# A change to a kernel

A Trainium2 kernel in raw Bass. Each change is traced through the code before it is run; then its result is given, and at the end why.

## The inputs

From the reference program:

~~~python
D_MODEL = 2048
BATCH = 1
SEQ = 256
DEPTH = 1
CHUNK = 64
Q_BLOCK = 128
MIX_WIDTH = D_MODEL
DIFF_HEADS = 4
DIFF_QK_DIM = 128
DIFF_V_DIM = 2 * DIFF_QK_DIM
DIFF_WIDTH = DIFF_HEADS * DIFF_V_DIM
GMLP_CHUNK = 128
GMLP_GROUPS = 8
GMLP_GROUP_DIM = 128
GMLP_WIDTH = GMLP_GROUPS * GMLP_GROUP_DIM
IN_DIM = 3 * DIFF_HEADS * 2 * DIFF_QK_DIM // 2 * 2 // 2 * 1 + 0
IN_DIM = 2 * (DIFF_HEADS * 2 * DIFF_QK_DIM) + DIFF_WIDTH + 2 * GMLP_WIDTH
NUM_BUCKETS = 32
MAX_DISTANCE = 128
FFN_HIDDEN = ((8 * D_MODEL // 3 + 255) // 256) * 256
PLE_DIM = 256
EPS = 1e-6
NEG_INF = -1e30
N_META = 16
POOL_WIDTH = D_MODEL
POOL_WINDOWS = (2, 4, 8, 16)
N_POOL_GROUPS = len(POOL_WINDOWS)
POOL_GROUP = POOL_WIDTH // N_POOL_GROUPS
CONV_WIDTH = D_MODEL
CONV_K = 3
N_BRANCHES = 2
FFN_HIDDEN_2 = ((8 * D_MODEL // 3 + 255) // 256) * 256
IN_PROJ_WIDTH = POOL_WIDTH + 3 * CONV_WIDTH + N_BRANCHES * D_MODEL
_drawn_inputs = setup_inputs
def setup_inputs(seed=0):
    out = dict(first_inputs(seed))
    for name, value in second_inputs(seed + 1).items():
        if name != "x":
            out[name + "_2"] = value
    return out
def setup_inputs(seed=0):
    import zlib
    import numpy as np
    out = dict(_drawn_inputs(seed))
    spreads = {}
    factors = {'lambda_k1': 2.957,
     'lambda_q2': 2.884,
     'gmlp_ln_b': 7.168,
     'norm_mix_g_2': 2.977,
     'b_gate_2': 8.0,
     'pool_scale_2': 30.933,
     'norm_ffn_g_2': 14.984,
     'norm_final_g_2': 7.719}
    for name, (base, spread) in spreads.items():
        noise = np.random.default_rng([zlib.crc32(name.encode()), seed]).standard_normal(out[name].shape)
        drawn = base * np.exp(spread * noise) if base else spread * noise
        out[name] = __import__('jax').numpy.asarray(drawn.astype(out[name].dtype))
    for name, factor in factors.items():
        out[name] = (out[name] * factor).astype(out[name].dtype)
    return out
~~~

## The kernel

This version passes the check below. Parts that the changes do not touch are left out, as marked.

~~~python
import math
from contextlib import ExitStack
import numpy as np
import concourse.bass as bass
from concourse import mybir
ALU = mybir.AluOpType
ACT = mybir.ActivationFunctionType
AXX = mybir.AxisListType.X
F32 = mybir.dt.float32
F32R = mybir.dt.float32r
P = 128
D = 2048
T = 256
META = 16
TM = META + T
KT = D // P
GC = 512
MT = GC // P
HID = 5632
HEADS = 4
CHUNK = 64
EPS = 1e-6
QSCALE = 128 ** -0.5
LAM_INIT = 0.8 - 0.6 * math.exp(-0.3 * 0)
NEG = -1e30
LINE = 512
WINDOWS = (2, 4, 8, 16)
VT0 = META - 2
BROW = 576
TV = TM - VT0
RAWS = 4
RING = 4
AHEAD = 3
LEFT = 1280
# ... lines 35 to 38 left out
    def __init__(self, name, turns, kinds, pieces, reads, loads, peel=0):
        self.name, self.turns, self.kinds, self.pieces = name, turns, kinds, pieces
        self.reads = reads
        self.loads = loads
        self.peel = peel
        self.per_turn = pieces * len(kinds)
def schedule():
    s = []
    def add(*a, **k):
        s.append(Segment(*a, **k))
    def pair(w, col, row=0):
        return [(w, row, col, 2 * GC), (w, row, col + GC, 2 * GC)]
# ... lines 51 to 77 left out
def ffn(add, name, n, gate, up, down, kinds, layout):
    src = n - 4
    for c, groups in enumerate((4, 4, 3)):
        first = 4 * GC * c
        add(f"{name}_up{c}", groups, ["gate", "up"], 8, ("A", "halves", src),
            [(gate[0], 0, gate[1] + first, GC), (up[0], 0, up[1] + first, GC)], peel=0 if c else 1)
        add(f"{name}_down{c}", 2, [kinds[c]] * 2, 2 * groups, ("B", layout, n),
            [(down, first, 0, 2 * GC), (down, first, GC, 2 * GC)], peel=2 if c == 2 else 0)
        n += groups
    return n + 4 if kinds[2] == "res_gate" else n
PER = {
# ... lines 89 to 93 left out
MORE = {"res_ffn": 2, "res_ffn2": 2, "part": 1, "res_gate": 1, "gate": 1, "up": 1, "plgate": 3, "ga": 1, "gbr": 1,
        "cg": 1, "cb": 1, "cout": 1, "u2": 2, "cv": 0}
SQUARED = {"res_ffn", "res_ffn2", "plgate"}
SIDE = {
    ("v", 0): ["token_squares"], ("v", 2): ["token_rstd"], ("v", 4): ["lines"], ("v", 6): ["row_rstd"],
    ("v", 7): ["read_bias"], ("v", 8): ["turn_ws"], ("v", 9): ["meta_rstd"],
    ("v", 11): ["lambda"],
    ("u", 13): ["spatial"], ("u", 15): ["gate_mix", "settle"], ("out", 3): ["turn_p"], ("out", 7): ["settle"],
    ("f1_up0", 6): ["ffn_rstd"], ("f1_up0", 7): ["settle"],
    ("plup", 3): ["split_meta"], ("ga", 6): ["double_rstd"], ("ga", 7): ["settle"],
    ("f2_up0", 3): ["turn_h0"], ("f2_up0", 5): ["settle"], ("f2_up0", 6): ["ffn_rstd"], ("f2_up0", 7): ["settle"],
    ("f2_up0", 11): ["turn_h1"], ("f2_up0", 15): ["settle"],
}
for _head in range(HEADS):
    for _step, _at in (("scores", 0), ("turn", 4), ("pv", 5), ("head_norm", 7)):
        _n = 1 + 6 * _head + _at
        SIDE.setdefault(("g", _n) if _n < 16 else ("u", _n - 16), []).append((_step, _head))
SIDE.setdefault(("u", 0), []).append("layer_norm")
class Tally:
    def __init__(self, sem):
        self.sem, self.n, self.turn, self.per = sem, 0, None, 0
    def mark(self, ins):
        ins.then_inc(self.sem, 1)
        self.n += 1
    def skip(self, k=1):
        self.n += k
    def now(self):
        return self.n if self.turn is None else self.turn * self.per + self.n
# ... lines 122 to 139 left out
def bass_two_blocks(nc, ins, out):
    SEGS, TOTAL = schedule()
    with ExitStack() as ctx:
        def sem(name):
            return ctx.enter_context(nc.semaphore(name))
        def sb(name, shape, dt=F32):
            return ctx.enter_context(nc.sbuf_tensor(name, shape, dt))
        def overlay(**shapes):
            with ExitStack() as own:
                return [own.enter_context(nc.sbuf_tensor(n, s[0], s[1])) if isinstance(s, tuple) else
                        own.enter_context(nc.sbuf_tensor(n, s, F32)) for n, s in shapes.items()]
# ... lines 151 to 153 left out
        A = sb("A", [P, KT, 2 * T], F32R)
        line, _, = overlay(line=[P, HEADS, LINE], pad_line=[P, 1])
        _, ln_rows = overlay(pad_ln=[P, 4 * BROW], ln_rows=[P, 2, 1024])
        _, qk = overlay(pad_qk=[P, 8 * BROW], qk=[P, 16, T])
        _, xtok = overlay(pad_x=[P, 8 * BROW], xtok=[P, 2, D])
        B = sb("B", [P, KT, BROW], F32R)
        h = sb("h", [P, KT, T])
        pb_copy = sb("pb_copy", [P, MT, T])
        work = sb("work", [P, MT, T])
        ident = sb("ident", [P, P])
        ones = sb("ones", [P, P])
        vec1 = sb("vec1", [P, V1N])
        vec2 = sb("vec2", [P, V2N])
        small = sb("small", [P, 64])
        r_row = sb("r_row", [P, TM])
        r_fin = sb("r_fin", [P, T])
        sumsq = sb("sumsq", [P, 2, T])
        tiny = sb("tiny", [P, 2, TM])
        rstd_meta = sb("rstd_meta", [P, META])
        metaT = sb("metaT", [P, KT, META])
        p_in = sb("p_in", [P, 2, T])
        V, U, Gt, bias, wsT, bs_row, probs, probsT = overlay(
            V=[P, 2, 1024], U=[P, 8, T], Gt=[P, 2, 1024], bias=[P, HEADS, T], wsT=[P, 8, P], bs_row=[P, 8, P],
            probs=[P, 2, 3 * P], probsT=[P, 3 * P])
        o_head = work[:, 0:2, :]
# ... lines 179 to 182 left out
        silu_s, UP, PT = overlay(silu_s=[P, MT, T], UP=[P, KT, T], PT=([P, 2, 2 * T], F32R))
        G1, G2 = overlay(G1=[P, KT, T], G2=[P, KT, T])
# ... lines 185 to 188 left out
        ps = ctx.enter_context(nc.psum_tensor("ps", [P, 8, 512], F32))
        skew = nc.dram_tensor("skewed_lines", [HEADS, P, LINE + 1], F32, kind="Internal").ap()
# ... lines 191 to 196 left out
        to_act, to_dve = sem("to_act"), sem("to_dve")
        v_to_pe, s_to_pe, pe_done = sem("v_to_pe"), sem("s_to_pe"), sem("pe_done")
        consts_set, vecs_landed, early_landed = sem("consts_set"), sem("vecs_landed"), sem("early_landed")
        gmlp_normed = sem("gmlp_normed")
# ... lines 201 to 203 left out
        skew_written, bias_landed, late_landed, stored = (
            sem("skew_written"), sem("bias_landed"), sem("late_landed"), sem("stored"))
        NVECS, NEARLY = 9, 9
        block = ctx.enter_context(nc.Block())
        def gain(name, k):
            v, at = (vec1, V1[name]) if name in V1 else (vec2, V2[name])
            return v[:, bass.ds(k + at, 1)]
        def row_of(r, n):
            return r.unsqueeze(1).to_broadcast([P, n, r.shape[1]])
        def some(buf, k, n, a, b):
            return buf[:, bass.ds(k, n), a:b]
        def by_token(x):
            return x.rearrange("p k t -> p t k")
        R = r_row[:, META:TM]
        V8 = V[:, :, :].rearrange("p a (k t) -> p (a k) t", t=T)
        o_sq = tiny[:, :, 0:T]
# ... lines 220 to 232 left out
            def small_loads():
                sp.dma_start(relb_in[:, :], ins["rel_bias"]).then_inc(early_landed, 16)
                sp.dma_start(onehot[:, :], ins["bucket_onehot"]).then_inc(early_landed, 16)
                sp.dma_start(ws_in[:, :, :], ins["gmlp_ws"][0].rearrange("g i j -> i g j")).then_inc(early_landed, 16)
                sp.dma_start(meta_in[:, :], ins["meta_tokens_2"]).then_inc(early_landed, 16)
                for j, name in enumerate(("lambda_q1", "lambda_k1", "lambda_q2", "lambda_k2")):
                    sp.dma_start(lamv[:, j, :], ins[name].to_broadcast([P, P])).then_inc(early_landed, 16)
                sp.dma_start(p_in[:, :, :], ins["p"][0, 0].rearrange("(a p) d -> p a d", p=P)).then_inc(early_landed, 16)
            def weights(name):
                w = ins[name]
                if name == "pool_w_2":
                    return w.rearrange("g (k p) n -> p (g k) n", p=P)
                return (w[0] if len(w.shape) == 3 else w).rearrange("(k p) n -> p k n", p=P)
# ... lines 246 to 271 left out
        PLUP = next(s for s in SEGS if s.name == "plup")
        def landed(n):
            extra = [sum(16 for u in range(2) if (PLUP.p0 // 2 + u) % RAWS == s) for s in range(RAWS)]
            first = PLUP.p0 // 2
            slot = n % RAWS
            return 16 * (n // RAWS + 1) + (extra[slot] if n >= first else 0)
        @block.gpsimd
        def _(pool):
            pool.memset(ident[:, :], 0.0).then_inc(consts_set, 1)
            pool.memset(ones[:, :], 1.0).then_inc(consts_set, 1)
            pool.wait_ge(consts_set, 2)
            pool.affine_select(out=ident[:, :], in_=ident[:, :], compare_op=ALU.not_equal, fill=1.0,
                               base=0, pattern=[[-1, P]], channel_multiplier=1).then_inc(consts_set, 1)
        def first_tile(seg, turn, g):
            if seg.kinds == ["gate", "up"]:
                return turn * MT
            if "cv" in seg.kinds:
                return turn * 2 * MT + g // 3 * MT
            return (turn * len(seg.kinds) + g) * MT
        def walk(eng, tallies, split, evacuate, side, last):
            at = {"split": AHEAD}
            for seg in SEGS:
                def run(turn, t):
                    base = seg.p0 + (t or 0) * seg.per_turn
                    def split_to(end):
                        while at["split"] < end:
                            n = turn * seg.per_turn + seg.p0 + at["split"]
                            if not isinstance(n, int) or n < TOTAL:
                                split(n, base + at["split"])
                            at["split"] += 1
                    for g, kind in enumerate(seg.kinds):
                        G = turn * len(seg.kinds) + seg.g0 + g
# ... lines 304 to 308 left out
                                def more():
                                    left[0] -= 1
                                    split_to(at["split"] + 1)
# ... lines 312 to 326 left out
        def _(act):
            asked, given, ready = Tally(to_act), Tally(to_dve), Tally(act_ready)
            own, pe_out, pe_in = Tally(s_step), Tally(pe_done), Tally(s_to_pe)
            def wait(tally):
                act.wait_ge(tally.sem, tally.now())
            def wait_alone(tally):
                act.wait_ge(tally.sem, tally.now())
                act.nop(nofuse=True)
            def split(n, slot):
                raw_slot = slot // 2 % RAWS
                if isinstance(n, int):
                    act.wait_ge(raw_landed[raw_slot], landed(n // 2))
                elif slot % 2 == 0 or slot < AHEAD:
                    act.wait_ge(raw_landed[raw_slot], turn_landed(n, slot))
                if not isinstance(n, int) or n >= RING:
                    act.wait_ge(pieces_used, n - RING + 1)
                act.activation(hi[:, slot % RING], raw[:, raw_slot, 2 * (slot % 2):2 * (slot % 2) + 2, :],
                               ACT.Copy).then_inc(hi_ready, 1)
            def turn_landed(n, slot):
                s = slot % (2 * RAWS)
                late = 16 * sum((PLUP.p0 // 2 + u) % RAWS == s // 2 for u in range(2)) if slot > PLUP.p0 else 0
                return (n - s) * (16 // (2 * RAWS)) + 16 + late
            before = [None]
            def copy_second(kind, G, end, b0):
                act.wait_ge(pieces_used, end)
                act.wait_ge(psum_free, G)
                if SQUARED & {kind, before[0]}:
                    wait(ready)
                before[0] = kind
                act.activation(pb_copy[:, :, :], ps[:, b0:b0 + 4, T:2 * T], ACT.Copy).then_inc(copied, 1)
            def high_parts(buf, k, a, src, name, n=MT):
                for i in range(n):
                    last = act.activation(buf[:, bass.ds(k + i, 1), a:a + T], src(i), ACT.Copy, scale=gain(name, k + i))
                return last
            def evacuate(kind, G, end, b0, gi, k, more):
# ... lines 362 to 365 left out
                if kind == "g":
                    act.wait_ge(psum_free, G + 1)
                    x = Gt[:, :, gi * GC:(gi + 1) * GC]
                    given.mark(act.activation(x, x, ACT.Gelu_apprx_tanh))
                    return
                if kind == "u":
                    act.wait_ge(psum_free, G + 1)
                    x = U[:, k:k + 4, :]
                    given.mark(act.activation(x, x, ACT.Gelu_apprx_tanh))
                    return
                if kind == "u2":
                    more()
# ... lines 378 to 381 left out
                    ready.skip()
                    return
                if kind == "tlast":
                    act.preload_act_table_set("natural_log_exp_and_others")
                    if isinstance(gi, int) and gi == MT - 1:
                        return
                    act.wait_ge(psum_free, G + 1)
# ... lines 389 to 410 left out
                elif kind == "gate":
                    asked.skip()
                    wait_alone(asked)
                    given.mark(act.activation(silu_s[:, :, :], work[:, :, :], ACT.Silu))
                elif kind in ("up", "cb", "cout"):
                    asked.skip()
                    wait_alone(asked)
                    given.mark(act.activation(some(A if kind == "cb" else B, k, 4, 0, T), work[:, :, :], ACT.Copy))
                    ready.skip()
                elif kind == "plgate":
                    act.wait_ge(psum_free, G + 1)
                    given.mark(act.activation(pb_copy[:, :, :], work[:, :, :], ACT.Sigmoid))
                    more()
                    asked.skip()
                    wait_alone(asked)
# ... lines 426 to 432 left out
                elif kind in ("ga", "gbr"):
                    asked.skip()
                    wait_alone(asked)
                    for i in range(MT):
                        last = act.activation((G1 if kind == "ga" else G2)[:, bass.ds(k + i, 1), :], work[:, i:i + 1, :],
                                              ACT.Sigmoid, bias=gain("bgate", k + i + (0 if kind == "ga" else KT)))
                    given.mark(last)
                else:
                    raise ValueError(kind)
            def rsqrt_start(var, mid, r):
                act.preload_act_table_set("natural_log_exp_and_others")
                asked.skip()
                wait(asked)
                own.mark(act.activation(mid, var, ACT.Ln))
                wait(own)
                given.mark(act.activation(r, mid, ACT.Exp, scale=-0.5))
            def side(step, G, more):
# ... lines 450 to 461 left out
                elif step == "lines":
# ... lines 463 to 465 left out
                    pe_in.mark(act.activation(line[:, 2:4, :], ps[:, 6:8, :], ACT.Copy))
                    wait(pe_in)
                    act.dma_start(skew[:, :, 0:LINE].rearrange("h p c -> p h c"), line[:, :, :]).then_inc(skew_written, 16)
                elif step == "row_rstd":
# ... lines 470 to 488 left out
                    asked.skip()
                    wait(asked)
                    given.mark(act.activation(small[:, 8:10], small[:, 6:8], ACT.Exp))
                elif step == "layer_norm":
                    rsqrt_start(small[:, 30:32], small[:, 34:36], small[:, 32:34])
                    more()
                    more()
                elif step == "spatial":
                    pe_out.skip(2)
                elif step == "gate_mix":
# ... lines 499 to 505 left out
                elif step == "turn_p":
                    pe_out.skip()
                    wait(pe_out)
                    act.activation(PT[:, :, 0:T], ps[:, 4 * ((G + 1) % 2), :].rearrange("p (k t) -> p k t", k=2), ACT.Copy).then_inc(to_dve, 1)
                    given.skip()
                elif step == "split_meta":
# ... lines 512 to 533 left out
                else:
                    name, hd = step
                    if name == "scores":
                        pe_out.skip()
                        more()
                        act.preload_act_table_set("natural_log_exp_and_others")
                        asked.skip()
                        wait(asked)
                        for blk, (a, b) in enumerate(((0, P), (P, 3 * P))):
# ... lines 543 to 547 left out
                    elif name == "turn":
                        pe_out.skip()
                        wait(pe_out)
                        pe_in.mark(act.activation(probsT[:, :], ps[:, 6, 0:3 * P], ACT.Copy))
                    elif name == "pv":
                        pe_out.skip()
                        asked.skip()
                        wait(asked)
                        pe_in.mark(act.activation(o_sq[:, :, :], o_head[:, :, :], ACT.Square))
                    elif name == "head_norm":
                        pe_out.skip()
                        more()
                        rsqrt_start(tiny[:, 0, 0:T], tiny[:, 1, 0:T], r_fin[:, :])
                        asked.skip()
                        wait(asked)
                        for i in range(2):
                            last = act.activation(B[:, 2 * hd + i, 0:T], o_head[:, i, :], ACT.Copy, scale=small[:, 20 + i:21 + i])
                        given.mark(last)
                        if hd % 2:
                            ready.skip()
# ... lines 568 to 577 left out
            def last():
                for a in range(2):
                    asked.skip()
                    wait(asked)
                    given.mark(act.activation(pb_copy[:, 2 * a:2 * a + 2, :], HT[:, a, D - GC:D].rearrange("p (a b) -> p a b", a=2),
                                              ACT.Square, accum_out=small[:, 43 + 4 * a:44 + 4 * a]))
                    rsqrt_start(small[:, 36 + a:37 + a], small[:, 38 + a:39 + a], r_tok[:, a:a + 1])
                    asked.skip()
                    wait(asked)
                    own.mark(act.activation(HT[:, a, LEFT:D], HT[:, a, LEFT:D], ACT.Copy, scale=r_tok[:, a:a + 1]))
                    wait(own)
                    act.dma_start(out[0, a * P:(a + 1) * P, LEFT:D], HT[:, a, LEFT:D]).then_inc(stored, 16)
            walk(act, {1: asked, 2: given, 3: ready}, split, evacuate, side, last)
        @block.vector
        def _(dve):
            own, asked, given, ready = Tally(v_step), Tally(to_act), Tally(to_dve), Tally(act_ready)
            pe_out, pe_in, second = Tally(pe_done), Tally(v_to_pe), Tally(copied)
            def wait(tally):
                dve.wait_ge(tally.sem, tally.now())
            def step(ins):
                own.mark(ins)
                wait(own)
            def hand(ins):
                asked.mark(ins)
            def split(n, slot):
                dve.wait_ge(hi_ready, n + 1)
                if not isinstance(n, int) or n >= RING:
                    dve.wait_ge(pieces_used, n - RING + 1)
                dve.tensor_tensor(lo[:, slot % RING], raw[:, slot // 2 % RAWS, 2 * (slot % 2):2 * (slot % 2) + 2, :],
                                  hi[:, slot % RING], ALU.subtract).then_inc(lo_ready, 1)
            def add_halves(G, b0, to):
                second.skip()
                wait(second)
                wait(given)
                wait(ready)
                dve.tensor_tensor(to, ps[:, b0:b0 + 4, 0:T], pb_copy[:, :, :], ALU.add).then_inc(psum_free, 1)
                dve.wait_ge(psum_free, G + 1)
            def low_parts(buf, k, a, src, name, n=MT):
                for i in range(n):
                    last = dve.scalar_tensor_tensor(out=buf[:, bass.ds(k + i, 1), a + (T if a == 0 else TM):a + (T if a == 0 else TM) + T],
                                                    in0=src(i), scalar=gain(name, k + i), in1=buf[:, bass.ds(k + i, 1), a:a + T],
                                                    op0=ALU.mult, op1=ALU.subtract)
                return last
            def add_squares(src, row):
                step(dve.tensor_reduce(tiny[:, row, 0:T], by_token(src), AXX, ALU.add))
                step(dve.tensor_tensor(sumsq[:, row, :], sumsq[:, row, :], tiny[:, row, 0:T], ALU.add))
            def evacuate(kind, G, end, b0, gi, k, more):
# ... lines 625 to 731 left out
                elif kind in ("cv", "cg"):
                    dve.wait_ge(pieces_used, end)
                    to = cvv if kind == "cv" else cvg
                    dve.tensor_tensor(to[:, :, :], ps[:, b0:b0 + 4, 0:TV], row_of(r_row[:, VT0:TM], MT), ALU.mult).then_inc(psum_free, 1)
                    if kind == "cg":
                        dve.wait_ge(psum_free, G + 1)
# ... lines 738 to 759 left out
            def times_gain(gi):
                dve.wait_ge(late_landed, 64)
                x = HT[:, :, bass.ds(gi * GC, GC)]
                dve.tensor_tensor(x, x, row_of(gfin_row[:, bass.ds(gi * GC, GC)], 2), ALU.mult)
            def finish_split(buf, k):
                given.skip()
                wait(given)
                ready.mark(dve.tensor_tensor(some(buf, k, 4, T, 2 * T), work[:, :, :], some(buf, k, 4, 0, T), ALU.subtract))
            def rsqrt(var, mid, r, src, scale, meanwhile=lambda: None):
                hand(dve.tensor_scalar(var, src, scale, EPS, ALU.mult, ALU.add))
                dve.wait_ge(to_act, asked.now())
                meanwhile()
                given.skip()
                wait(given)
                step(dve.tensor_tensor(mid, r, r, ALU.mult))
                step(dve.scalar_tensor_tensor(out=mid, in0=mid, scalar=-0.5, in1=var, op0=ALU.mult, op1=ALU.mult))
                return dve.scalar_tensor_tensor(out=r, in0=mid, scalar=1.5, in1=r, op0=ALU.add, op1=ALU.mult)
            def side(what, G, more):
# ... lines 778 to 788 left out
                elif what == "row_rstd":
# ... lines 790 to 794 left out
                    pe_in.mark(dve.tensor_copy(R, ps[:, 3, 0:T]))
                    wait(pe_in)
                elif what == "read_bias":
                    dve.wait_ge(bias_landed, 16)
# ... lines 799 to 820 left out
                    step(dve.tensor_tensor(small[:, 10:11], small[:, 9:10], small[:, 8:9], ALU.subtract))
                    step(dve.tensor_scalar(small[:, 11:12], small[:, 10:11], -LAM_INIT, None, ALU.add))
                    step(dve.tensor_scalar(small[:, 20:22], vec1[:, V1["subln"]:V1["subln"] + 2], 1.0 - LAM_INIT, None, ALU.mult))
                elif what == "layer_norm":
                    wait(given)
                    stats = r_fin[:, :]
                    for a in range(2):
                        for b in range(2):
                            last = dve.bn_stats(stats[:, 12 * a + 6 * b:12 * a + 6 * b + 6], Gt[:, a, b * GC:(b + 1) * GC])
                        step(last)
                    for a in range(2):
                        last = dve.bn_aggr(small[:, 26 + 2 * a:28 + 2 * a], stats[:, 12 * a:12 * a + 12])
                    step(last)
                    step(rsqrt(small[:, 30:32], small[:, 34:36], small[:, 32:34], small[:, 27:31:2], 1.0))
                    dve.wait_ge(late_landed, 48)
                    for a in range(2):
                        last = dve.tensor_scalar(Gt[:, a, :], Gt[:, a, :], small[:, 26 + 2 * a:27 + 2 * a], small[:, 32 + a:33 + a],
                                                 ALU.subtract, ALU.mult)
                    step(last)
                    more()
                    step(dve.tensor_tensor(Gt[:, :, :], Gt[:, :, :], row_of(ln_rows[:, 0, :], 2), ALU.mult))
                    more()
                    dve.tensor_tensor(Gt[:, :, :], Gt[:, :, :], row_of(ln_rows[:, 1, :], 2), ALU.add).then_inc(gmlp_normed, 1)
                elif what == "spatial":
                    for c in range(2):
                        pe_out.skip()
                        wait(pe_out)
# ... lines 848 to 852 left out
                elif what == "gate_mix":
                    wait(pe_in)
                    wait(given)
                    for c in range(2):
# ... lines 857 to 878 left out
                elif what == "ffn_rstd":
# ... lines 880 to 882 left out
                    step(rsqrt(tiny[:, 0, 0:T], tiny[:, 1, 0:T], R, ps[:, b, 0:T], 1.0 / D,
                               lambda: pe_in.mark(dve.memset(sumsq[:, :, :], 0.0))))
                    wait(pe_in)
                elif what == "double_rstd":
                    b = 4 * ((G + 1) % 2)
                    pe_out.skip()
                    wait(pe_out)
                    step(rsqrt(tiny[:, 0, 0:T], tiny[:, 1, 0:T], r_fin[:, :], ps[:, b, 0:T], 1.0 / D,
                               lambda: pe_in.mark(dve.tensor_copy(sumsq[:, 1, :], ps[:, b, T:2 * T]))))
                    wait(pe_in)
                    step(dve.tensor_tensor(tiny[:, 0, 0:T], r_fin[:, :], r_fin[:, :], ALU.mult))
                    step(dve.tensor_tensor(tiny[:, 1, 0:T], tiny[:, 0, 0:T], sumsq[:, 1, :], ALU.mult))
# ... lines 895 to 897 left out
                elif what in ("turn_h0", "turn_h1"):
                    pe_out.skip()
                    if what == "turn_h1":
                        dve.wait_ge(s_to_pe, 1 + 2 * HEADS + 2)
                else:
                    name, hd = what
                    if name == "scores":
# ... lines 905 to 929 left out
                        pe_out.skip()
                    elif name == "pv":
                        pe_out.skip()
                        wait(pe_out)
                        hand(dve.tensor_copy(o_head[:, :, :], ps[:, 7, :].rearrange("p (e t) -> p e t", e=2)))
                    elif name == "head_norm":
                        pe_out.skip()
                        wait(pe_out)
                        pe_in.mark(dve.tensor_copy(tiny[:, 1, 0:T], ps[:, 6, 0:T]))
                        wait(pe_in)
                        step(rsqrt(tiny[:, 0, 0:T], tiny[:, 1, 0:T], r_fin[:, :], tiny[:, 1, 0:T], 1.0 / 256, more))
                        hand(dve.tensor_tensor(o_head[:, :, :], o_head[:, :, :], row_of(r_fin[:, :], 2), ALU.mult))
                        given.skip()
                        wait(given)
                        for i in range(2):
                            last = dve.scalar_tensor_tensor(out=B[:, 2 * hd + i, T:2 * T], in0=o_head[:, i, :],
                                                            scalar=small[:, 20 + i:21 + i], in1=B[:, 2 * hd + i, 0:T],
                                                            op0=ALU.mult, op1=ALU.subtract)
                        if hd % 2:
# ... lines 949 to 955 left out
            pe_in.mark(dve.tensor_copy(vec2[:, :], ps[:, 7, P:P + V2N]))
            wait(pe_in)
            def x_low(c):
                given.skip()
                wait(given)
                ready.mark(low_parts(A, 4 * c, 0, lambda i: h[:, 4 * c + i:4 * c + i + 1, :], "attn"))
# ... lines 962 to 987 left out
        def _(pe):
            done, v_in, s_in = Tally(pe_done), Tally(v_to_pe), Tally(s_to_pe)
            def wait(tally):
                pe.wait_ge(tally.sem, tally.now())
# ... lines 992 to 1006 left out
            def high(slot, kk, m):
                return hi[:, slot % RING, kk, m * P:(m + 1) * P]
            def low(slot, kk, m):
                return lo[:, slot % RING, kk, m * P:(m + 1) * P]
            def piece(seg, g, j, slot, b0, n):
                buf, layout, _ = seg.reads
                X = {"A": A, "B": B, "PT": PT}[buf]
# ... lines 1014 to 1061 left out
            def side(seg, what, G):
                if what in ("token_squares", "token_rstd", "read_bias", "lambda", "gate_mix", "split_meta"):
                    pass
                elif what == "lines":
                    v_in.skip()
                    wait(v_in)
                    pe.wait_ge(to_act, 4)
                    for hd in range(HEADS):
                        last = pe.matmul(ps[:, (2, 3, 6, 7)[hd], :], relb[:, hd, :], onehot[:, :], start=True, stop=True)
                    done.mark(last)
                elif what == "row_rstd":
                    v_in.skip()
                    wait(v_in)
                    s_in.skip()
                    wait(s_in)
                    for a in range(2):
                        last = pe.matmul(ps[:, 3, a * P:(a + 1) * P], rb[:, a, :], ident[:, :], start=True, stop=True)
                    done.mark(last)
                elif what == "turn_ws":
                    v_in.skip()
                    wait(v_in)
                    for g in range(8):
                        pe.transpose(ps[:, 2 + g // 4, (g % 4) * P:(g % 4 + 1) * P], ws_in[:, g, :], ident[:, :])
# ... lines 1085 to 1087 left out
                elif what == "meta_rstd":
                    v_in.skip()
                    wait(v_in)
                    done.mark(pe.matmul(ps[:, 7, 0:META], ones[:, :], tiny[:, 1, 0:META], start=True, stop=True))
                    v_in.skip()
                elif what == "layer_norm":
                    pass
                elif what == "spatial":
                    pe.wait_ge(gmlp_normed, 1)
                    pe.wait_ge(act_ready, 6)
                    for c in range(2):
# ... lines 1099 to 1112 left out
                elif what == "settle":
                    wait(v_in)
                    wait(s_in)
                elif what in ("ffn_rstd", "double_rstd"):
                    b = 4 * ((G + 1) % 2)
# ... lines 1118 to 1132 left out
                elif isinstance(what, tuple):
                    name, hd = what
                    if name == "scores":
                        if hd == 0:
                            v_in.skip(4)
                            wait(v_in)
                        for m in range(2):
                            q, kk = qk[:, 2 * hd + m, :], qk[:, 8 + 2 * hd + m, :]
# ... lines 1141 to 1144 left out
                    elif name == "turn":
                        wait(v_in)
                        for j in range(3):
                            last = pe.transpose(ps[:, 6, j * P:(j + 1) * P], probs[:, 0, j * P:(j + 1) * P], ident[:, :])
                        done.mark(last)
                    elif name == "pv":
                        s_in.skip()
                        wait(s_in)
                        for e in range(2):
                            c = hd * 256 + e * P
                            pe.matmul(ps[:, 7, e * T:(e + 1) * T], V[:, 0, c:c + P], probsT[:, 0:T], start=True, stop=False)
                            last = pe.matmul(ps[:, 7, e * T + P:(e + 1) * T], V[:, 1, c:c + P], probsT[:, T:3 * P],
                                             start=False, stop=True)
                        done.mark(last)
                    elif name == "head_norm":
                        s_in.skip()
                        wait(s_in)
                        for e in range(2):
                            last = pe.matmul(ps[:, 6, 0:T], ones[:, :], o_sq[:, e, :], start=(e == 0), stop=(e == 1))
                        done.mark(last)
                        v_in.skip()
            def last_pieces(seg, b0):
                first = seg.pieces - RING
                for a in range(2):
                    for j in range(first, seg.pieces):
                        n = TOTAL - seg.pieces + j
                        if a == 0:
                            pe.wait_ge(lo_ready, n + 1)
                        for kk in range(2):
                            k = 2 * j + kk
                            Xh, Xl = B[:, k, a * P:(a + 1) * P], B[:, k, T + a * P:T + (a + 1) * P]
                            to = ps[:, b0 + a, :]
                            pe.matmul(to, Xh, hi[:, n % RING, kk, :], start=False, stop=False)
                            pe.matmul(to, Xh, lo[:, n % RING, kk, :], start=False, stop=False)
                            last = pe.matmul(to, Xl, hi[:, n % RING, kk, :], start=False, stop=j == seg.pieces - 1 and kk == 1)
                        if a == 1:
                            last.then_inc(pieces_used, 1)
                    if a == 0:
                        last.then_inc(half_done, 1)
            for seg in SEGS:
                def run(turn, t):
                    for g, kind in enumerate(seg.kinds):
                        G = turn * len(seg.kinds) + seg.g0 + g
# ... lines 1188 to 1192 left out
                        if t == 0 and g == 0 and seg.name == "qk":
                            wait(v_in)
                            wait(s_in)
                        at_end = isinstance(G, int) and G == SEGS[-1].g0 + MT - 1
                        for j in range(seg.pieces - RING if at_end else seg.pieces):
# ... lines 1198 to 1209 left out
def bucket_onehot():
    rel = np.arange(LINE) - (T - 1)
    n = np.abs(rel)
    large = 8 + (np.log(np.maximum(n, 1).astype(np.float32) / np.float32(8)) / np.float32(math.log(16)) * np.float32(8)).astype(np.int32)
    bucket = np.where(rel > 0, 16, 0) + np.where(n < 8, n, np.minimum(large, 15))
    return (bucket[None, :] == np.arange(32)[:, None]).astype(np.float32)
_INS = ["x", "p", "w_in", "w_out", "attn_norm_g", "ffn_norm_g", "final_norm_g", "lambda_q1", "lambda_k1", "lambda_q2",
# ... lines 1217 to 1219 left out
def kernel(**inputs):
# ... lines 1221 to 1224 left out
    for name in _INS + ["bucket_onehot"]:
        a = np.ascontiguousarray(inputs[name]) if name in inputs else bucket_onehot()
        arrays[f"in_{name}_dram"] = a
        ins[name] = nc.dram_tensor(f"in_{name}_dram", a.shape, mybir.dt.from_np(a.dtype), kind="ExternalInput").ap()
    out = nc.dram_tensor("out_dram", (1, T, D), F32, kind="ExternalOutput").ap()
# ... lines 1230 to 1233 left out
~~~

## The check

Each version is built for the chip and then run in the instruction-level simulator with its race detector on. The run must end, and the outputs must be finite and agree with the reference within bounds. A version can fail by a data race, a semaphore race, a deadlock, NaN or inf, wrong values, a read of memory that it has not written, or a refusal by the build. The simulator fills memory that was never written with NaN and refuses most reads of bytes that still belong to an earlier tile. The race detector takes semaphore waits and drains, with what follows from them, as order. Queue order serves between TensorE's matmuls and transposes, except in the row-tile case below; on another engine it does not order a compute instruction's write after an earlier compute instruction's read, whatever the distance. It also counts as data races, when nothing orders them, two engines on one PSUM bank and 32-partition quadrant, reads included; two matmuls from different row tiles of one tiling mode into one bank and quadrant; and two Pool instructions in which different Q7 cores both read or both write the same 16 partitions, the cores being counted from each operand's start partition. A wait on an engine's compute instruction covers its earlier compute instructions. Most reads of SBUF or PSUM bytes last written under another tensor's name are refused, padding included.

## Change 1, to the kernel above

~~~diff
--- before.py
+++ after.py
@@ -98,17 +98,18 @@
     ("v", 0): ["token_squares"], ("v", 2): ["token_rstd"], ("v", 4): ["lines"], ("v", 6): ["row_rstd"],
     ("v", 7): ["read_bias"], ("v", 8): ["turn_ws"], ("v", 9): ["meta_rstd"],
     ("v", 11): ["lambda"],
-    ("u", 13): ["spatial"], ("u", 15): ["gate_mix", "settle"], ("out", 3): ["turn_p"], ("out", 7): ["settle"],
+    ("u", 14): ["spatial"], ("u", 15): ["gate_mix", "settle"], ("out", 3): ["turn_p"], ("out", 7): ["settle"],
     ("f1_up0", 6): ["ffn_rstd"], ("f1_up0", 7): ["settle"],
     ("plup", 3): ["split_meta"], ("ga", 6): ["double_rstd"], ("ga", 7): ["settle"],
     ("f2_up0", 3): ["turn_h0"], ("f2_up0", 5): ["settle"], ("f2_up0", 6): ["ffn_rstd"], ("f2_up0", 7): ["settle"],
     ("f2_up0", 11): ["turn_h1"], ("f2_up0", 15): ["settle"],
 }
 for _head in range(HEADS):
-    for _step, _at in (("scores", 0), ("turn", 4), ("pv", 5), ("head_norm", 7)):
+    for _step, _at in (("scores", 0), ("turn", 4), ("pv", 6), ("head_norm", 7), ("turn_out", 9)):
         _n = 1 + 6 * _head + _at
         SIDE.setdefault(("g", _n) if _n < 16 else ("u", _n - 16), []).append((_step, _head))
-SIDE.setdefault(("u", 0), []).append("layer_norm")
+for _step, _at in (("norm_stats", 0), ("norm_scale", 1), ("norm_gain", 2), ("norm_bias", 4)):
+    SIDE.setdefault(("u", _at), []).insert(0, _step)
 class Tally:
     def __init__(self, sem):
         self.sem, self.n, self.turn, self.per = sem, 0, None, 0
@@ -170,6 +171,7 @@
         sumsq = sb("sumsq", [P, 2, T])
         tiny = sb("tiny", [P, 2, TM])
         rstd_meta = sb("rstd_meta", [P, META])
+        ln_stats = sb("ln_stats", [P, 24])
         metaT = sb("metaT", [P, KT, META])
         p_in = sb("p_in", [P, 2, T])
         V, U, Gt, bias, wsT, bs_row, probs, probsT = overlay(
@@ -366,12 +368,12 @@
                 if kind == "g":
                     act.wait_ge(psum_free, G + 1)
                     x = Gt[:, :, gi * GC:(gi + 1) * GC]
-                    given.mark(act.activation(x, x, ACT.Gelu_apprx_tanh))
+                    given.mark(with_function(x, x, ACT.Gelu_apprx_tanh))
                     return
                 if kind == "u":
                     act.wait_ge(psum_free, G + 1)
                     x = U[:, k:k + 4, :]
-                    given.mark(act.activation(x, x, ACT.Gelu_apprx_tanh))
+                    given.mark(with_function(x, x, ACT.Gelu_apprx_tanh))
                     return
                 if kind == "u2":
                     more()
@@ -382,7 +384,7 @@
                     ready.skip()
                     return
                 if kind == "tlast":
-                    act.preload_act_table_set("natural_log_exp_and_others")
+                    log_exp_tables()
                     if isinstance(gi, int) and gi == MT - 1:
                         return
                     act.wait_ge(psum_free, G + 1)
@@ -411,7 +413,7 @@
                 elif kind == "gate":
                     asked.skip()
                     wait_alone(asked)
-                    given.mark(act.activation(silu_s[:, :, :], work[:, :, :], ACT.Silu))
+                    given.mark(with_function(silu_s[:, :, :], work[:, :, :], ACT.Silu))
                 elif kind in ("up", "cb", "cout"):
                     asked.skip()
                     wait_alone(asked)
@@ -419,7 +421,7 @@
                     ready.skip()
                 elif kind == "plgate":
                     act.wait_ge(psum_free, G + 1)
-                    given.mark(act.activation(pb_copy[:, :, :], work[:, :, :], ACT.Sigmoid))
+                    given.mark(with_function(pb_copy[:, :, :], work[:, :, :], ACT.Sigmoid))
                     more()
                     asked.skip()
                     wait_alone(asked)
@@ -434,13 +436,21 @@
                     asked.skip()
                     wait_alone(asked)
                     for i in range(MT):
-                        last = act.activation((G1 if kind == "ga" else G2)[:, bass.ds(k + i, 1), :], work[:, i:i + 1, :],
+                        last = with_function((G1 if kind == "ga" else G2)[:, bass.ds(k + i, 1), :], work[:, i:i + 1, :],
                                               ACT.Sigmoid, bias=gain("bgate", k + i + (0 if kind == "ga" else KT)))
                     given.mark(last)
                 else:
                     raise ValueError(kind)
+            tables = ["none"]
+            def log_exp_tables():
+                if tables[0] != "log_exp":
+                    act.preload_act_table_set("natural_log_exp_and_others")
+                tables[0] = "log_exp"
+            def with_function(out, x, function, **more):
+                tables[0] = "other"
+                return act.activation(out, x, function, **more)
             def rsqrt_start(var, mid, r):
-                act.preload_act_table_set("natural_log_exp_and_others")
+                log_exp_tables()
                 asked.skip()
                 wait(asked)
                 own.mark(act.activation(mid, var, ACT.Ln))
@@ -489,10 +499,10 @@
                     asked.skip()
                     wait(asked)
                     given.mark(act.activation(small[:, 8:10], small[:, 6:8], ACT.Exp))
-                elif step == "layer_norm":
+                elif step == "norm_stats":
                     rsqrt_start(small[:, 30:32], small[:, 34:36], small[:, 32:34])
-                    more()
-                    more()
+                elif step in ("norm_scale", "norm_gain", "norm_bias"):
+                    pass
                 elif step == "spatial":
                     pe_out.skip(2)
                 elif step == "gate_mix":
@@ -536,7 +546,7 @@
                     if name == "scores":
                         pe_out.skip()
                         more()
-                        act.preload_act_table_set("natural_log_exp_and_others")
+                        log_exp_tables()
                         asked.skip()
                         wait(asked)
                         for blk, (a, b) in enumerate(((0, P), (P, 3 * P))):
@@ -548,20 +558,22 @@
                     elif name == "turn":
                         pe_out.skip()
                         wait(pe_out)
-                        pe_in.mark(act.activation(probsT[:, :], ps[:, 6, 0:3 * P], ACT.Copy))
+                        pe_in.mark(act.activation(probsT[:, :], ps[:, 2, 0:3 * P], ACT.Copy))
                     elif name == "pv":
                         pe_out.skip()
-                        asked.skip()
-                        wait(asked)
-                        pe_in.mark(act.activation(o_sq[:, :, :], o_head[:, :, :], ACT.Square))
+                        wait(pe_out)
+                        for a in range(2):
+                            last = act.activation(o_sq[:, a, :], ps[:, 7, a * T:(a + 1) * T], ACT.Square,
+                                                  accum_out=small[:, 26 + a:27 + a])
+                        given.mark(last)
                     elif name == "head_norm":
+                        more()
+                        rsqrt_start(small[:, 60:62], small[:, 62:64], small[:, 28:30])
+                    elif name == "turn_out":
                         pe_out.skip()
-                        more()
-                        rsqrt_start(tiny[:, 0, 0:T], tiny[:, 1, 0:T], r_fin[:, :])
-                        asked.skip()
-                        wait(asked)
+                        wait(pe_out)
                         for i in range(2):
-                            last = act.activation(B[:, 2 * hd + i, 0:T], o_head[:, i, :], ACT.Copy, scale=small[:, 20 + i:21 + i])
+                            last = act.activation(B[:, 2 * hd + i, 0:T], ps[:, 6, i * T:(i + 1) * T], ACT.Copy, scale=small[:, 20 + i:21 + i])
                         given.mark(last)
                         if hd % 2:
                             ready.skip()
@@ -771,6 +783,8 @@
                 meanwhile()
                 given.skip()
                 wait(given)
+                return newton(var, mid, r)
+            def newton(var, mid, r):
                 step(dve.tensor_tensor(mid, r, r, ALU.mult))
                 step(dve.scalar_tensor_tensor(out=mid, in0=mid, scalar=-0.5, in1=var, op0=ALU.mult, op1=ALU.mult))
                 return dve.scalar_tensor_tensor(out=r, in0=mid, scalar=1.5, in1=r, op0=ALU.add, op1=ALU.mult)
@@ -821,26 +835,31 @@
                     step(dve.tensor_tensor(small[:, 10:11], small[:, 9:10], small[:, 8:9], ALU.subtract))
                     step(dve.tensor_scalar(small[:, 11:12], small[:, 10:11], -LAM_INIT, None, ALU.add))
                     step(dve.tensor_scalar(small[:, 20:22], vec1[:, V1["subln"]:V1["subln"] + 2], 1.0 - LAM_INIT, None, ALU.mult))
-                elif what == "layer_norm":
-                    wait(given)
-                    stats = r_fin[:, :]
+                elif what == "norm_stats":
+                    wait(given)
                     for a in range(2):
                         for b in range(2):
-                            last = dve.bn_stats(stats[:, 12 * a + 6 * b:12 * a + 6 * b + 6], Gt[:, a, b * GC:(b + 1) * GC])
+                            last = dve.bn_stats(ln_stats[:, 12 * a + 6 * b:12 * a + 6 * b + 6], Gt[:, a, b * GC:(b + 1) * GC])
                         step(last)
                     for a in range(2):
-                        last = dve.bn_aggr(small[:, 26 + 2 * a:28 + 2 * a], stats[:, 12 * a:12 * a + 12])
+                        last = dve.bn_aggr(small[:, 48 + 2 * a:50 + 2 * a], ln_stats[:, 12 * a:12 * a + 12])
                     step(last)
-                    step(rsqrt(small[:, 30:32], small[:, 34:36], small[:, 32:34], small[:, 27:31:2], 1.0))
+                    hand(dve.tensor_scalar(small[:, 30:32], small[:, 49:53:2], 1.0, EPS, ALU.mult, ALU.add))
+                    given.skip()
+                elif what == "norm_scale":
+                    wait(given)
+                    step(newton(small[:, 30:32], small[:, 34:36], small[:, 32:34]))
+                    step(dve.tensor_tensor(small[:, 48:52:2], small[:, 48:52:2], small[:, 32:34], ALU.mult))
+                    for a in range(2):
+                        last = dve.tensor_scalar(Gt[:, a, :], Gt[:, a, :], small[:, 32 + a:33 + a], small[:, 48 + 2 * a:49 + 2 * a],
+                                                 ALU.mult, ALU.subtract)
+                    step(last)
+                elif what == "norm_gain":
                     dve.wait_ge(late_landed, 48)
-                    for a in range(2):
-                        last = dve.tensor_scalar(Gt[:, a, :], Gt[:, a, :], small[:, 26 + 2 * a:27 + 2 * a], small[:, 32 + a:33 + a],
-                                                 ALU.subtract, ALU.mult)
-                    step(last)
-                    more()
                     step(dve.tensor_tensor(Gt[:, :, :], Gt[:, :, :], row_of(ln_rows[:, 0, :], 2), ALU.mult))
-                    more()
+                elif what == "norm_bias":
                     dve.tensor_tensor(Gt[:, :, :], Gt[:, :, :], row_of(ln_rows[:, 1, :], 2), ALU.add).then_inc(gmlp_normed, 1)
+                    dve.wait_ge(gmlp_normed, 1)
                 elif what == "spatial":
                     for c in range(2):
                         pe_out.skip()
@@ -898,7 +917,7 @@
                 elif what in ("turn_h0", "turn_h1"):
                     pe_out.skip()
                     if what == "turn_h1":
-                        dve.wait_ge(s_to_pe, 1 + 2 * HEADS + 2)
+                        dve.wait_ge(s_to_pe, 1 + HEADS + 2)
                 else:
                     name, hd = what
                     if name == "scores":
@@ -930,19 +949,19 @@
                         pe_out.skip()
                     elif name == "pv":
                         pe_out.skip()
-                        wait(pe_out)
-                        hand(dve.tensor_copy(o_head[:, :, :], ps[:, 7, :].rearrange("p (e t) -> p e t", e=2)))
+                        given.skip()
                     elif name == "head_norm":
+                        wait(given)
+                        step(rsqrt(small[:, 60:62], small[:, 62:64], small[:, 28:30], small[:, 26:28], 1.0 / 256, more))
+                        for a in range(2):
+                            last = dve.tensor_scalar(o_head[:, a, :], ps[:, 7, a * T:(a + 1) * T], small[:, 28 + a:29 + a], None, ALU.mult)
+                        pe_in.mark(last)
+                    elif name == "turn_out":
                         pe_out.skip()
-                        wait(pe_out)
-                        pe_in.mark(dve.tensor_copy(tiny[:, 1, 0:T], ps[:, 6, 0:T]))
-                        wait(pe_in)
-                        step(rsqrt(tiny[:, 0, 0:T], tiny[:, 1, 0:T], r_fin[:, :], tiny[:, 1, 0:T], 1.0 / 256, more))
-                        hand(dve.tensor_tensor(o_head[:, :, :], o_head[:, :, :], row_of(r_fin[:, :], 2), ALU.mult))
                         given.skip()
                         wait(given)
                         for i in range(2):
-                            last = dve.scalar_tensor_tensor(out=B[:, 2 * hd + i, T:2 * T], in0=o_head[:, i, :],
+                            last = dve.scalar_tensor_tensor(out=B[:, 2 * hd + i, T:2 * T], in0=ps[:, 6, i * T:(i + 1) * T],
                                                             scalar=small[:, 20 + i:21 + i], in1=B[:, 2 * hd + i, 0:T],
                                                             op0=ALU.mult, op1=ALU.subtract)
                         if hd % 2:
@@ -1090,7 +1109,7 @@
                     wait(v_in)
                     done.mark(pe.matmul(ps[:, 7, 0:META], ones[:, :], tiny[:, 1, 0:META], start=True, stop=True))
                     v_in.skip()
-                elif what == "layer_norm":
+                elif what in ("norm_stats", "norm_scale", "norm_gain", "norm_bias"):
                     pass
                 elif what == "spatial":
                     pe.wait_ge(gmlp_normed, 1)
@@ -1145,24 +1164,23 @@
                     elif name == "turn":
                         wait(v_in)
                         for j in range(3):
-                            last = pe.transpose(ps[:, 6, j * P:(j + 1) * P], probs[:, 0, j * P:(j + 1) * P], ident[:, :])
+                            last = pe.transpose(ps[:, 2, j * P:(j + 1) * P], probs[:, 0, j * P:(j + 1) * P], ident[:, :])
                         done.mark(last)
                     elif name == "pv":
                         s_in.skip()
                         wait(s_in)
+                        heads = slice(hd * T, (hd + 1) * T)
+                        pe.matmul(ps[:, 7, 0:T], probsT[:, 0:P], V[:, 0, heads], start=True, stop=True)
+                        pe.matmul(ps[:, 7, T:2 * T], probsT[:, P:2 * P], V[:, 0, heads], start=True, stop=False)
+                        done.mark(pe.matmul(ps[:, 7, T:2 * T], probsT[:, 2 * P:3 * P], V[:, 1, heads], start=False, stop=True))
+                    elif name == "head_norm":
+                        v_in.skip()
+                    elif name == "turn_out":
+                        wait(v_in)
                         for e in range(2):
-                            c = hd * 256 + e * P
-                            pe.matmul(ps[:, 7, e * T:(e + 1) * T], V[:, 0, c:c + P], probsT[:, 0:T], start=True, stop=False)
-                            last = pe.matmul(ps[:, 7, e * T + P:(e + 1) * T], V[:, 1, c:c + P], probsT[:, T:3 * P],
-                                             start=False, stop=True)
+                            for a in range(2):
+                                last = pe.transpose(ps[:, 6, e * T + a * P:e * T + (a + 1) * P], o_head[:, a, e * P:(e + 1) * P], ident[:, :])
                         done.mark(last)
-                    elif name == "head_norm":
-                        s_in.skip()
-                        wait(s_in)
-                        for e in range(2):
-                            last = pe.matmul(ps[:, 6, 0:T], ones[:, :], o_sq[:, e, :], start=(e == 0), stop=(e == 1))
-                        done.mark(last)
-                        v_in.skip()
             def last_pieces(seg, b0):
                 first = seg.pieces - RING
                 for a in range(2):
~~~

### Trace

1. The hunks in order.
 - `SIDE`: spatial moves u13→u14, pv offset 5→6, `turn_out` is added at offset 9, and `layer_norm` becomes four steps at u0, u1, u2, u4, each inserted first.
 - Allocation: a new `ln_stats` [P,24].
 - ACT: activation calls go through `with_function`/`log_exp_tables`; `turn` reads bank 2; `pv` squares bank 7 with `accum_out` into small 26:28; `head_norm` takes a rsqrt on small 60:64 and 28:30; `turn_out` reads bank 6.
 - DVE: `newton` is split out, the norm is split over small 48:52 and `ln_stats`, `turn_h1` waits for `1 + HEADS + 2`, `head_norm` scales bank 7 into `o_head`, and `turn_out` reads bank 6.
 - PE: transposes go to bank 2, pv uses swapped operands in bank 7, and `turn_out` makes four transposes into bank 6.

2. Positions, `_n = 1 + 6*head + at`.
 - Head 0: scores g1, turn g5, pv g7, head_norm g8, turn_out g10.
 - Head 1: g7, g11, g13, g14, u0. Head 2: g13, u1, u3, u4, u6. Head 3: u3, u7, u9, u10, u12.
 - Shared cells: g7 = pv0 then scores1; g13 = pv1 then scores2; u3 = pv2 then scores3.
 - With the insertions: u0 = norm_stats, turn_out1; u1 = norm_scale, turn2; u2 = norm_gain; u4 = norm_bias, head_norm2.
 - Every engine reads the same list, and each name has a branch on all three engines.

3. Counts per head.
 - `pe_done`: PE marks scores (hidden mark), turn, pv, turn_out, which is four as before. ACT skips once in each of those four; its head_norm no longer skips. DVE skips in turn, pv and turn_out, with the scores line hidden.
 - `to_act`: old DVE hands were the pv copy, rsqrt and the scaled product; now only rsqrt's. ACT skips once, in `rsqrt_start`.
 - - `to_dve`: outside scores, ACT marks pv, rsqrt, turn_out; DVE skips in pv, inside rsqrt, in turn_out.
 - - `v_to_pe`: outside scores, one mark, `pe_in.mark(last)`, against `v_in.skip()` in head_norm.
 - `s_to_pe`: pv's mark is gone and PE's head_norm skip with it. The total falls by four, which is what `1 + HEADS + 2` states. All agree.

4. Bank 2. Can turn h overwrite scores that are still being read? PE does `wait(v_in)` for the probabilities, which DVE marks after consuming the scores; the exact bank lines are left out. Can scores h+1 at g7 overwrite `ps[:, 2, 0:3 * P]` while ACT copies it? The pv step precedes scores in that cell, and its `s_in.skip(); wait(s_in)` waits for that very copy. The order of the list closes this for g7, g13 and u3.

5. Bank 7. PE writes pv, ACT waits `pe_out` and squares it, DVE `wait(given)` and then reads it again after rsqrt. ACT and DVE are never together there. The next pv write follows PE's `wait(v_in)` in turn_out, which covers DVE's two scaling reads. DVE's head_norm has no direct PE wait, but the path PE→ACT→`given` orders it.
 Accumulation: the 0:T group finishes with one matmul. The T:2T group starts with `start=True` and its second matmul adds. Per the Trainium skill's PSUM page, a start clears the bits of the whole bank but not the data, so the finished 0:T half survives.

6. Bank 6. turn_out h writes after head_norm h's DVE mark. DVE's reads in turn_out h-1 precede that mark, and ACT's reads precede those through `given`. DVE's new read waits `given`, so ACT's copy is over. The old transposes into bank 6 have gone, so turn1 at g11 does not meet turn_out0's readers at g10.

7. Values. `probsT[:, 0:P]` is keys 0 by queries 0; P:2P is keys 0 by queries 1; 2P:3P is keys 1 by queries 1. The old pair gave the same products with operands exchanged. `heads` is hd*256 to (hd+1)*256, V's 256 columns for the head. Bank 7 holds token block a at a*T, 256 features each, so `accum_out` is the sum over features per token, scaled by 1/256. Transposing `o_head[:, a, e*P:(e+1)*P]` to column e*T + a*P returns feature block e by tokens. The subln scale at 20+i is per feature, as before. The `accum_out` tile needs no prior clear: `last` uses it so.

8. SBUF hazards. `o_sq` is now only a sink; ACT's next write there is after the chain `given`→DVE→`v_in`→PE→`pe_out`. The same chain protects small 26:28 from the next pv: pv1 at g13 follows turn_out0 at g10. ACT writes 28:30 after `wait(asked)`, behind DVE's earlier reads. `o_head` read by PE is complete before ACT's turn_out and DVE's later use of `work`.

9. Does turn_out2 destroy `ln_rows`? That overlay starts at 4*BROW floats and spans 2048, thus B rows 4 to 7. turn_out2 writes B rows 4,5 at u6. The last read is norm_bias at u4, followed by `dve.wait_ge(gmlp_normed, 1)`, before head_norm2's `v_to_pe` mark in the same cell. PE's turn_out2 waits that mark and ACT waits PE. Closed. Heads 0 and 1 touch rows 0 to 3, outside `ln_rows`.

10. Norm. bn_aggr puts mean, var at 48,49 and 50,51. `49:53:2` picks the two variances and `48:52:2` the means. Means become mean*rstd; then Gt*rstd − mean*rstd is the old result. Each producer before norm_bias goes through `step`, or through `hand` with `wait(given)` at u1. In u0 the norm's given skip comes before turn_out1's on both engines. `ln_stats` is fully written by four bn_stats of six columns before bn_aggr reads it.

11. Spatial waits `act_ready` 6. Head 3's mark now falls at u12, still before u14, and covers the reads of bank 6. Its body is partly left out. The `more()` calls leave the norm on both ACT and DVE; how the remaining splits catch up is in a left-out part of walk, but turn_out makes none and AHEAD keeps three pieces ready. No cycle shows in the printed lines.

12. Tables. Only Gelu, Silu and Sigmoid mark the set as other; Copy and Square stay. The Trainium skill's ScalarE page says the back end puts a load before every activation that needs one, so a skipped preload costs time at most. Closures are defined before `walk` runs.

13. Operands. ACT and DVE read PSUM in fp32, PE reads SBUF, and no Pool or DMA touches PSUM. Columns 60:64 lie inside `small`'s 64. `ln_stats` adds 96 bytes; the total cannot be formed because several allocations are left out.

14. No fault is established. The riskiest new access is the transpose into bank 2 and its ACT copy next to the following scores; `wait(s_in)` in pv, listed before scores, closes it. What remains open is hidden: columns of `small` used by scores, and space. The forecast is a pass.

Verdict before the run: it passes the check (chance of passing: 85 in 100).

### Result

The version passed the check. It also gave the right result on a Trainium2 chip.

## Why change 1 passed

A near version failed with a data race:

~~~text
RaceCondition: Single-core race (core 0)
WRITE(B) without proper synchronization with prior op WRITE(ln_rows) that updates late_landed to 32, but this WRITE only waited on late_landed >= 0. The prior op is SDMA packets on HWDGE queue of Activation (qActDynamicHW) engines 0,1,2,3,4,5,6,7,8,9,10,11,12,13,14,15 (#3 on engine 0).
Prior Instruction I-2168 : ACT DMACopy out=[dt.float32@ln_rows_set:[[2048, 128], [1, 1024]]] in=[dt.float32@in_gmlp_ln_g_dram_set:[[0, 128], [1, 1024]]] queue=qActDynamicHW mode=Copy oob_is_err=True cce_op=AluOpType.bypass single_packet=False ant_dge_precooked=True  update:S[late_landed]+=16
[cut]
~~~

From that version to this one (the hunks that bear on the fault; 3 others are left out):

~~~diff
--- before.py
+++ after.py
@@ -106,9 +106,9 @@
 }
 for _head in range(HEADS):
-    for _step, _at in (("scores", 0), ("turn", 4), ("pv", 6), ("head_norm", 8)):
+    for _step, _at in (("scores", 0), ("turn", 4), ("pv", 6), ("head_norm", 7), ("turn_out", 9)):
         _n = 1 + 6 * _head + _at
         SIDE.setdefault(("g", _n) if _n < 16 else ("u", _n - 16), []).append((_step, _head))
-for _step, _at in (("norm_stats", 0), ("norm_scale", 1), ("norm_gain", 6), ("norm_bias", 8)):
-    SIDE.setdefault(("u", _at), []).append(_step)
+for _step, _at in (("norm_stats", 0), ("norm_scale", 1), ("norm_gain", 2), ("norm_bias", 4)):
+    SIDE.setdefault(("u", _at), []).insert(0, _step)
 class Tally:
     def __init__(self, sem):
@@ -559,18 +559,20 @@
                         pe_out.skip()
                         wait(pe_out)
-                        pe_in.mark(act.activation(probsT[:, :], ps[:, 6, 0:3 * P], ACT.Copy))
+                        pe_in.mark(act.activation(probsT[:, :], ps[:, 2, 0:3 * P], ACT.Copy))
                     elif name == "pv":
                         pe_out.skip()
-                        asked.skip()
-                        wait(asked)
-                        pe_in.mark(act.activation(o_sq[:, :, :], o_head[:, :, :], ACT.Square))
+                        wait(pe_out)
+                        for a in range(2):
+                            last = act.activation(o_sq[:, a, :], ps[:, 7, a * T:(a + 1) * T], ACT.Square,
+                                                  accum_out=small[:, 26 + a:27 + a])
+                        given.mark(last)
                     elif name == "head_norm":
+                        more()
+                        rsqrt_start(small[:, 60:62], small[:, 62:64], small[:, 28:30])
+                    elif name == "turn_out":
                         pe_out.skip()
-                        more()
-                        rsqrt_start(tiny[:, 0, 0:T], tiny[:, 1, 0:T], r_fin[:, :])
-                        asked.skip()
-                        wait(asked)
+                        wait(pe_out)
                         for i in range(2):
-                            last = act.activation(B[:, 2 * hd + i, 0:T], o_head[:, i, :], ACT.Copy, scale=small[:, 20 + i:21 + i])
+                            last = act.activation(B[:, 2 * hd + i, 0:T], ps[:, 6, i * T:(i + 1) * T], ACT.Copy, scale=small[:, 20 + i:21 + i])
                         given.mark(last)
                         if hd % 2:
@@ -858,4 +860,5 @@
                 elif what == "norm_bias":
                     dve.tensor_tensor(Gt[:, :, :], Gt[:, :, :], row_of(ln_rows[:, 1, :], 2), ALU.add).then_inc(gmlp_normed, 1)
+                    dve.wait_ge(gmlp_normed, 1)
                 elif what == "spatial":
                     for c in range(2):
@@ -947,17 +950,17 @@
                     elif name == "pv":
                         pe_out.skip()
-                        wait(pe_out)
-                        hand(dve.tensor_copy(o_head[:, :, :], ps[:, 7, :].rearrange("p (e t) -> p e t", e=2)))
+                        given.skip()
                     elif name == "head_norm":
+                        wait(given)
+                        step(rsqrt(small[:, 60:62], small[:, 62:64], small[:, 28:30], small[:, 26:28], 1.0 / 256, more))
+                        for a in range(2):
+                            last = dve.tensor_scalar(o_head[:, a, :], ps[:, 7, a * T:(a + 1) * T], small[:, 28 + a:29 + a], None, ALU.mult)
+                        pe_in.mark(last)
+                    elif name == "turn_out":
                         pe_out.skip()
-                        wait(pe_out)
-                        pe_in.mark(dve.tensor_copy(tiny[:, 1, 0:T], ps[:, 6, 0:T]))
-                        wait(pe_in)
-                        step(rsqrt(tiny[:, 0, 0:T], tiny[:, 1, 0:T], r_fin[:, :], tiny[:, 1, 0:T], 1.0 / 256, more))
-                        hand(dve.tensor_tensor(o_head[:, :, :], o_head[:, :, :], row_of(r_fin[:, :], 2), ALU.mult))
                         given.skip()
                         wait(given)
                         for i in range(2):
-                            last = dve.scalar_tensor_tensor(out=B[:, 2 * hd + i, T:2 * T], in0=o_head[:, i, :],
+                            last = dve.scalar_tensor_tensor(out=B[:, 2 * hd + i, T:2 * T], in0=ps[:, 6, i * T:(i + 1) * T],
                                                             scalar=small[:, 20 + i:21 + i], in1=B[:, 2 * hd + i, 0:T],
                                                             op0=ALU.mult, op1=ALU.subtract)
@@ -1162,22 +1165,21 @@
                         wait(v_in)
                         for j in range(3):
-                            last = pe.transpose(ps[:, 6, j * P:(j + 1) * P], probs[:, 0, j * P:(j + 1) * P], ident[:, :])
+                            last = pe.transpose(ps[:, 2, j * P:(j + 1) * P], probs[:, 0, j * P:(j + 1) * P], ident[:, :])
                         done.mark(last)
                     elif name == "pv":
                         s_in.skip()
                         wait(s_in)
+                        heads = slice(hd * T, (hd + 1) * T)
+                        pe.matmul(ps[:, 7, 0:T], probsT[:, 0:P], V[:, 0, heads], start=True, stop=True)
+                        pe.matmul(ps[:, 7, T:2 * T], probsT[:, P:2 * P], V[:, 0, heads], start=True, stop=False)
+                        done.mark(pe.matmul(ps[:, 7, T:2 * T], probsT[:, 2 * P:3 * P], V[:, 1, heads], start=False, stop=True))
+                    elif name == "head_norm":
+                        v_in.skip()
+                    elif name == "turn_out":
+                        wait(v_in)
                         for e in range(2):
-                            c = hd * 256 + e * P
-                            pe.matmul(ps[:, 7, e * T:(e + 1) * T], V[:, 0, c:c + P], probsT[:, 0:T], start=True, stop=False)
-                            last = pe.matmul(ps[:, 7, e * T + P:(e + 1) * T], V[:, 1, c:c + P], probsT[:, T:3 * P],
-                                             start=False, stop=True)
+                            for a in range(2):
+                                last = pe.transpose(ps[:, 6, e * T + a * P:e * T + (a + 1) * P], o_head[:, a, e * P:(e + 1) * P], ident[:, :])
                         done.mark(last)
-                    elif name == "head_norm":
-                        s_in.skip()
-                        wait(s_in)
-                        for e in range(2):
-                            last = pe.matmul(ps[:, 6, 0:T], ones[:, :], o_sq[:, e, :], start=(e == 0), stop=(e == 1))
-                        done.mark(last)
-                        v_in.skip()
             def last_pieces(seg, b0):
                 first = seg.pieces - RING
~~~

The weak place is B's storage. `ln_rows` lies over B from `pad_ln=[P, 4 * BROW]`: floats 2304 to 4351, rows 4 to 7. Its gain half, floats 2304 to 3327, lies in rows 4 and 5, which head 2 overwrites.

In this version `norm_gain` runs at u2 with `dve.wait_ge(late_landed, 48)`, and `norm_bias` at u4. That cell lists `norm_bias` first because of `insert(0, _step)`, and it ends with `dve.wait_ge(gmlp_normed, 1)`. Only then does DVE reach head 2's `pe_in.mark(last)`. PE's `turn_out` does `wait(v_in)` and ACT does `wait(pe_out)` before writing B at u6. The DMA's arrival and both reads therefore come before the write.

The near version had `("norm_gain", 6), ("norm_bias", 8)` and `("head_norm", 8)`, which puts head 2's B write at 1+12+8 = 21, u5, ahead of the wait at u6. The message shows exactly that: a WRITE(B) that "only waited on late_landed >= 0" against the gain DMA. The writer is not named; head 2's `head_norm` copy on ACT is likely. The deciding rule comes from the message: a write over a DMA's destination needs proper synchronization with that DMA, here by a wait, direct or inherited, on `late_landed`. The Trainium skill's DMA page agrees that only the full increment means the data has landed.

The trace in hindsight. The forecast was right. Step 9 decided it: it found the rows, the cells and the chain to ACT. It did not name `late_landed`, the link that orders the DMA itself, and step 14 ranked bank 2 as riskiest.

Step 3 is false in "ACT skips once, in `rsqrt_start`": the printed scores branch also has `asked.skip()`, so it is two per head, and its list of old hands lacks the matching scores hand. The conclusion that counts agree stands, since scores did not change there.

Steps 3 and 4 rested in part on left-out scores lines, step 11 on left-out spatial and walk lines, with a guess about pieces kept ready. The pass settles, for the checker, the doubts in step 14 about `small` columns and space. The chip result was right too.

To carry over. When steps of a schedule move in a kernel whose buffers share storage, compare the new cell of each overwrite with the cell that waits for the overlaid buffer's DMA and with its last read, then follow the semaphore chain from that wait to the writing engine.
